# A change to a kernel

A Trainium2 kernel in raw Bass. Each change is traced through the code before it is run; then its result is given, and at the end why.

## The inputs

From the reference program:

~~~python
D_MODEL = 1024
BATCH = 1
SEQ = 512
DEPTH = 1
MIX_WIDTH = D_MODEL
DIFF_WIDTH = MIX_WIDTH // 2
RET_WIDTH = MIX_WIDTH - DIFF_WIDTH
N_DIFF_HEADS = 4
DIFF_V_DIM = DIFF_WIDTH // N_DIFF_HEADS
DIFF_QK_DIM = DIFF_V_DIM // 2
N_RET_HEADS = 4
RET_V_DIM = RET_WIDTH // N_RET_HEADS
RET_QK_DIM = RET_V_DIM // 2
DIFF_QK_COLS = N_DIFF_HEADS * 2 * DIFF_QK_DIM
RET_QK_COLS = N_RET_HEADS * RET_QK_DIM
SPLIT_SIZES = (DIFF_QK_COLS, DIFF_QK_COLS, DIFF_WIDTH, RET_QK_COLS, RET_QK_COLS, RET_WIDTH, RET_WIDTH)
SPLIT_POINTS = (512, 1024, 1536, 1792, 2048, 2560)
IN_COLS = 3072
ROPE_THETA = 500000.0
ROPE_FRACTION = 4
RET_THETA = 10000.0
Q_BLOCK = 128
RET_CHUNK = 128
N_KEYS = 128
N_EXPERTS = N_KEYS * N_KEYS
PEER_HEADS = 8
PEER_TOPK = 16
PEER_KEY_DIM = 256
PEER_TOKEN_BLOCK = 128
EPS = 1e-6
CONV_W = D_MODEL
CONV_K = 3
M_HEADS = 8
M_V = D_MODEL
M_DV = M_V // M_HEADS
M_DK = M_DV // 2
M_QK = M_HEADS * M_DK
QK_CONV_K = 4
CHUNK = 64
P_HEADS = 8
P_TOPK = 16
P_DQ = 256
def setup_inputs(seed=0):
    out = dict(first_inputs(seed))
    for name, value in second_inputs(seed + 1).items():
        if name != "x":
            out[name + "_2"] = value
    return out
def setup_inputs(seed=0):
    import zlib
    import numpy as np
    out = dict(_drawn_inputs(seed))
    spreads = {}
    factors = {'diff_lambda': 3.338,
     'norm1_pre_2': 3.222,
     'norm1_post_2': 4.41,
     'b_igate_2': 64.0,
     'mh_norm_w_2': 6.051,
     'norm2_post_2': 8.0}
    for name, (base, spread) in spreads.items():
        noise = np.random.default_rng([zlib.crc32(name.encode()), seed]).standard_normal(out[name].shape)
        drawn = base * np.exp(spread * noise) if base else spread * noise
        out[name] = __import__('jax').numpy.asarray(drawn.astype(out[name].dtype))
    for name, factor in factors.items():
        out[name] = (out[name] * factor).astype(out[name].dtype)
    return out
~~~

## The kernel

This version passes the check below. Parts that the changes do not touch are left out, as marked.

~~~python
from contextlib import ExitStack
import numpy as np
import concourse.bass as bass
from concourse import mybir
F32 = mybir.dt.float32
BF16 = mybir.dt.bfloat16
U32 = mybir.dt.uint32
ALU = mybir.AluOpType
ACT = mybir.ActivationFunctionType
AX = mybir.AxisListType.X
P = 128
D = 1024
T = 512
TB = T // P
DC = D // P
# ... lines 16 to 20 left out
PH = 8
HP = 2 * PH
NK = 128
K = 16
SLOTS = PH * K
PAIR = 2
SLAB = DC * 512
HALF = SLAB // 2
GB = 2
RING = 6
GROUP = RING // 2
# ... lines 32 to 34 left out
ROUNDS = 4
DT = (TB - GB) * P
TILES = NK
BODY = 4
CK = 32
CHUNKS = NK // CK
STEPS = CK // BODY
TG = 8
PARTS = 3
SGROUPS = DT // TG
RGROUPS = SGROUPS // ROUNDS
ON_DVE = 3
TURN = 16
# ... lines 48 to 62 stand in the diff
S_O2 = S_V2 + N_V
S_BR = S_O2 + N_O
S_OUT2 = S_BR + N_BR
S_WQ2 = S_OUT2 + N_OUT2
S_EXP2 = S_WQ2 + N_WQ + N_Z
N_SLABS = S_EXP2 + N_EXP
# ... lines 69 to 73 left out
class Count:
    def __init__(self, eng, sem):
        self.eng, self.sem, self.n = eng, sem, 0
    def inc(self, ins):
        self.n = self.n + 1
        return ins.then_inc(self.sem, 1)
    def wait(self):
        self.eng.wait_ge(self.sem, self.n)
def build(nc, d, out):
    with ExitStack() as ctx:
        def sb(name, shape, dt=F32):
            return ctx.enter_context(nc.sbuf_tensor(name, shape, dt))
        def ps(name, shape):
            return ctx.enter_context(nc.psum_tensor(name, shape, F32))
        def sem(name):
            return ctx.enter_context(nc.semaphore(name))
        x_res = sb("x_res", [P, TB, D])
        xn = sb("xn", [P, TB, D])
        hT = sb("hT", [P, DC, T])
        wring = sb("wring", [P, PAIR, SLAB])
        NRING, NSPREAD = RING * 2 * D, 2 * DT * CK
        ring = sb("ring", [P, NRING + NSPREAD])
        ident = sb("ident_sb", [P, P])
        tri = sb("tri_sb", [P, P])
        iota2 = sb("iota2", [P, NK, 2], BF16)
        zeros = sb("zeros", [1, P + 512], BF16)
        stat = sb("stat", [P, 192])
        eid = sb("eid", [P, SLOTS, GB], U32)
        gate = sb("gate", [P, SLOTS, GB])
        keys = sb("keys", [P, 2, DT], BF16)
        parts = sb("parts", [P, DT // 2, PARTS, 2], BF16)
# ... lines 105 to 111 stand in the diff
        coef = sb("coef", [P, RING])
        proj = ps("proj", [P, 4, 512])
        tps = ps("tps", [P, 2, 512])
        obk = ps("obk", [P, 2, 512])
        def part(t, at, n):
            return t[:, at:at + n]
        rows = part(ring, 0, NRING).rearrange("p (r n) -> p r n", r=RING)
        spread = part(ring, NRING, NSPREAD).rearrange("p (k t n) -> p k t n", k=2, t=DT)
        work = part(ring, 16384, 8192)
# ... lines 121 to 131 left out
        dv = part(ring, 6144, 2048).rearrange("p (b n) -> p b n", b=TB)
# ... lines 133 to 152 left out
        aT = part(work, 3072, 1024).rearrange("p (k n) -> p k n", k=2)
        rP = part(work, 4096, 4096).rearrange("p (k j n) -> p k j n", k=2, j=TB)
# ... lines 155 to 159 left out
        LONG, SHORT = 4, 4
# ... lines 161 to 172 left out
        half_u = part(small, 256, 2 * TB * K).bitcast(U32).rearrange("p (b c k) -> p b c k", b=TB, c=2)
        half_b = part(small, 384, TB * K).bitcast(BF16)
        tops = part(ring, NRING + 4096, 1024).rearrange("p (b g k) -> p b g k", b=TB, g=HP)
# ... lines 176 to 183 stand in the diff
        vaug = part(ring, 0, TB * MH * (P + 1)).rearrange("p (b h n) -> p b h n", b=TB, h=MH)
        yaT = part(ring, 4128, 4096).rearrange("p (c t) -> p c t", c=DC)
        qT2 = part(ring, 8224, 2048).rearrange("p (c t) -> p c t", c=4)
        kT2 = part(ring, 10272, 2048).rearrange("p (c t) -> p c t", c=4)
        mixT = part(ring, 8224, 4096).rearrange("p (c t) -> p c t", c=DC)
        ymT = part(ring, 0, 4096).rearrange("p (c t) -> p c t", c=DC)
# ... lines 190 to 222 left out
        ccol = part(stat, 84, 8)
        in_x, in_cst, in_g1, in_blk1 = sem("in_x"), sem("in_cst"), sem("in_g1"), sem("in_blk1")
        in_keys, in_bias, in_late, in_conv = sem("in_keys"), sem("in_bias"), sem("in_late"), sem("in_conv")
        in_lstm, in_mhg, in_post, stored = sem("in_lstm"), sem("in_mhg"), sem("in_post"), sem("stored")
        in_mod1, in_mod2, in_last, ada_stored = sem("in_mod1"), sem("in_mod2"), sem("in_last"), sem("ada_stored")
        slab = [sem(f"slab{q}") for q in range(2 * PAIR)]
        row = [sem(f"row{r}") for r in range(RING)]
        mm_done, mm_free = sem("mm_done"), sem("mm_free")
        tr_done, tr_free = sem("tr_done"), sem("tr_free")
        rms_done, xn_ready, x_ready = sem("rms_done"), sem("xn_ready"), sem("x_ready")
        rotated, lam_arg, lam_exp = sem("rotated"), sem("lam_arg"), sem("lam_exp")
        dec_arg, dec_done = sem("dec_arg"), sem("dec_done")
        sc_done, sc_max, sc_exp, a_ready = sem("sc_done"), sem("sc_max"), sem("sc_exp"), sem("a_ready")
        o_done, o_free, hn_arg, hn_done = sem("o_done"), sem("o_free"), sem("hn_arg"), sem("hn_done")
        rs_done, rp_ready, mix_ready = sem("rs_done"), sem("rp_ready"), sem("mix_ready")
        key_done, key_free = sem("key_done"), sem("key_free")
        g_arg, g_exp, eid_ready, idx_ready = sem("g_arg"), sem("g_exp"), sem("eid_ready"), sem("idx_ready")
        dot_done, gelu_done, coef_done = sem("dot_done"), sem("gelu_done"), sem("coef_done")
        choice_set, hot1_set, hot_ready = sem("choice_set"), sem("hot1_set"), sem("hot_ready")
        away_set, hot2_ready = sem("away_set"), sem("hot2_ready")
        spread_done, spread_free = sem("spread_done"), sem("spread_free")
        z_done, z_act, coef_t_ready = sem("z_done"), sem("z_act"), sem("coef_t_ready")
        slot_free, acc_done, acc_free = sem("slot_free"), sem("acc_done"), sem("acc_free")
        zeros_set, out_ready, paced = sem("zeros_set"), sem("out_ready"), sem("paced")
        c_silu, c_copied, qk_conv, qk_ready = sem("c_silu"), sem("c_copied"), sem("qk_conv"), sem("qk_ready")
        v_ones, if_done, if_act, ln_done = sem("v_ones"), sem("if_done"), sem("if_act"), sem("ln_done")
        rows_ready, cols_done, cols_ready, nm_done = sem("rows_ready"), sem("cols_done"), sem("cols_ready"), sem("nm_done")
        w_arg, w_exp, p_ready, num_done, num_free = (sem("w_arg"), sem("w_exp"), sem("p_ready"), sem("num_done"),
# ... lines 251 to 256 stand in the diff
        def in_pairs(t):
            return t.rearrange("p (t u) -> p t u", u=2)
        def out_row(tb):
            return hT[:, 2 * tb:2 * tb + 2, :]
# ... lines 261 to 272 left out
        def _(sp):
            sp.dma_start(x_res[:, :, :], d["x"].rearrange("(b p) n -> p b n", p=P)).then_inc(in_x, 16)
            def quarter(q):
                return wring[:, q // 2, q % 2 * HALF:(q % 2 + 1) * HALF]
            for q in range(2 * PAIR):
                sp.dma_start(quarter(q), d["slabs"][q]).then_inc(slab[q], 16)
            def reload(first, n, whole):
                with sp.Fori(0, n // PAIR) as it:
                    pair = it + first // PAIR
# ... lines 282 to 291 stand in the diff
            reload(S_WQ2, N_WQ + N_Z + N_EXP - PAIR, False)
            with sp.Fori(0, TB) as tb:
# ... lines 294 to 318 left out
        def _(pe):
# ... lines 320 to 330 left out
            def half_landed(q, pair):
                pe.wait_ge(slab[q], pair * 16 + 16)
            def bank_free(job):
                pe.wait_ge(mm_free, job + 1)
            def token_major(first, n, lhs):
                with pe.Fori(0, n // PAIR) as it:
                    pair = it + first // PAIR
                    for k in range(PAIR):
                        half_landed(2 * k, pair)
                        for tb in range(TB):
# ... lines 341 to 346 left out
                            m.then_inc(mm_done, 1)
            def transposed_tile(k, j, rhs):
                for c in range(DC):
                    at = (j * DC + c) * P
                    m = pe.matmul(proj[:, j, :], wring[:, k, at:at + P], rhs[:, c, :],
                                  start=(c == 0), stop=(c == DC - 1))
                m.then_inc(mm_done, 1)
            def all_read(first):
                pe.wait_ge(mm_free, 4 * first + 4)
            def transposed(first, n, rhs):
                with pe.Fori(0, n // PAIR) as it:
                    pair = it + first // PAIR
# ... lines 359 to 372 left out
            token_major(S_IN1, 4, hT)
            turn_staged(0, 0)
            turn_staged(1, 1)
            token_major(S_IN1 + 4, 2, hT)
# ... lines 377 to 383 stand in the diff
                    pe.wait_ge(sc_exp, n - 1)
                for m in range(2):
                    q = slice(QK * m, QK * m + QK)
                    s = pe.matmul(proj[:, 2 * (n % 2) + m, :], dqT[q, h, tb * P:(tb + 1) * P], dkT[q, h, :],
# ... lines 388 to 390 left out
                pe.wait_ge(a_ready, n + 1)
                transposes(TR_A + n, [atile[:, n % 2, c * P:(c + 1) * P] for c in range(4)])
            def weigh(n):
                h, tb = units[n]
                pe.wait_ge(tr_free, TR_A + n + 1)
# ... lines 396 to 402 stand in the diff
            for n in range(1, len(units) + 2):
                if n < len(units):
                    scores(n)
                if n >= 2:
# ... lines 407 to 412 stand in the diff
                q = slice(QK * (h % 2), QK * (h % 2) + QK)
                for j in range(TB):
                    if h:
                        pe.wait_ge(rp_ready, TB * (h - 1) + j + 1)
                    pe.matmul(proj[:, j, :], rqkT[q, 2 + h // 2, j * P:(j + 1) * P], rqkT[q, h // 2, :],
                              start=True, stop=True).then_inc(rs_done, 1)
# ... lines 419 to 428 stand in the diff
                if h < H:
# ... lines 430 to 437 stand in the diff
                pe.wait_ge(in_keys, 16 * (layer + 1))
                with pe.Fori(0, PH // 2) as it:
                    pair = it + first // PAIR
                    def key_scores(g):
                        pe.wait_ge(mm_free, pair * 8 + (4 * (g // 2) + g % 2 + 1 + 4))
                        pe.wait_ge(key_free, it * 4 + (layer * HP + g + 1))
                        bank = tps if g < 2 else obk
# ... lines 445 to 448 left out
                    for a in range(2):
                        half_landed(2 * a, pair)
                        for j in range(2):
                            bank_free(pair * 8 + (4 * a + j))
                            transposed_tile(a, j, hT)
                        half_landed(2 * a + 1, pair)
                        for j in range(2):
# ... lines 456 to 467 stand in the diff
                    if t % 2 == 0:
                        half_landed(n // 2 % 4, n // 8)
                    bank_free(n)
                    expert_tile(n // 4 % 2, n % 4)
            def sub_keys(it, g):
                return subk[:, bass.ds(it * 4 + g, 1), :].rearrange("p g n -> p (g n)")
            def clear_sum(start):
                for c in range(2 * (TB - GB)):
# ... lines 476 to 493 stand in the diff
                pe.wait_ge(spread_free, grp + 1)
                for t in range(TG):
                    for c in range(PARTS):
                        m = pe.matmul(tps[:, k, t * CK:(t + 1) * CK], hot2[:, k, t, :], hot1[:, c, k, t // 2, :, t % 2],
                                      start=(c == 0), stop=(c == PARTS - 1))
                m.then_inc(spread_done, 1)
            def choices(layer, job):
                pe.wait_ge(key_free, layer * HP + HP + 4)
                pe.wait_ge(choice_set, layer + 1)
                for b in range(TB - GB):
# ... lines 504 to 519 stand in the diff
                        spread_group(n + (layer * CHUNKS + c) * SGROUPS, j % 2)
                def dots_tile(tile, j):
                    k, at = j // 2, (j % 2) * HALF
                    pe.wait_ge(z_act, tile + (layer * (TILES - CK) - CK - 1 + 4))
                    for c in range(DC):
                        m = pe.matmul(obk[:, j % 2, 0:DT], wring[:, k, at + c * P:at + (c + 1) * P], hT[:, c, GB * P:T],
                                      start=(c == 0), stop=(c == DC - 1))
                    m.then_inc(z_done, 1)
                def sum_tile(tile, j, k, at, jobs):
# ... lines 529 to 534 left out
                    m.then_inc(mm_done, jobs)
# ... lines 536 to 546 left out
                for c in range(1, CHUNKS):
                    def step(it, last):
                        pair = it + (first + CK // BODY) // PAIR + (c - 1) * STEPS
# ... lines 550 to 563 left out
                clear_sum(False).then_inc(acc_done, 1)
            norm_transposes(TR_F1, xn, xn_ready, TB, 1)
            pe.wait_ge(tr_free, TR_F1 + 8)
# ... lines 567 to 576 stand in the diff
            all_read(S_CONV)
            transposed(S_CONV, N_CONV, hT)
            all_read(S_QK2)
            transposed(S_QK2, N_QK, hT)
            all_read(S_V2)
            token_major(S_V2, N_V, hT)
# ... lines 583 to 597 left out
            def gate_rows(h):
                if h >= 2:
                    pe.wait_ge(w_arg, TB * (h - 1))
                pe.matmul(tps[:, h % 2, :], sel[0:MH, h, :], mrow[0:MH, 3, :], start=True, stop=True).then_inc(nm_done, 1)
# ... lines 602 to 608 left out
            def lstm_values(h):
# ... lines 610 to 612 left out
                for b in range(TB):
                    for s in range(b + 1):
                        at = sum(T - P * u for u in range(s)) + (b - s) * P
# ... lines 616 to 632 left out
            with pe.Fori(0, N_BR // PAIR) as it:
                pair = it + S_BR // PAIR
# ... lines 635 to 640 left out
            all_read(S_OUT2)
            pe.wait_ge(mixT_ready, DC)
            token_major(S_OUT2, N_OUT2, mixT)
            norm_transposes(TR_F2, xn, xn_ready, 3 * TB, 1)
            pe.wait_ge(tr_free, TR_F2 + 8)
# ... lines 646 to 652 stand in the diff
            steps = Count(act, act_s)
            for t, n in ((gain1, "attn_norm_g"),):
                act.dma_start(t, d[n]).then_inc(in_g1, 16)
            for t, n in ((ident[:, :], "ident"), (iota, "iota")):
                act.dma_start(t, d[n]).then_inc(in_cst, 16)
            for t, n in ((rope, "rope"), (part(work, 5120, 2 * NTOE), "dist"), (diffg, "diff_norm_g"),
                         (retg, "ret_norm_g"), (lamp, "diff_lambda"), (rdec, "ret_log_decay"), (ccol, "c_2"),
                         (gain2, "ffn_norm_g")):
                act.dma_start(t, d[n]).then_inc(in_blk1, 16)
# ... lines 662 to 669 left out
            def turned(job, n, dst):
                for j in range(n):
                    act.wait_ge(tr_done, job + j + 1)
                    act.activation(dst(j), tps[:, (job + j) % 2, :].rearrange("p (c t) -> p c t", c=4),
                                   ACT.Copy).then_inc(tr_free, 1)
            def norm_turned(job, t):
                turned(job, 2 * TB, lambda j: t[:, 4 * (j % 2):4 * (j % 2) + 4, (j // 2) * P:(j // 2 + 1) * P])
            def take(s, tb, dst, func):
                act.wait_ge(mm_done, 4 * s + tb + 1)
                act.activation(dst, proj[:, tb, :], func).then_inc(mm_free, 1)
# ... lines 680 to 684 left out
            for tb in range(TB):
                take(1, tb, stg[:, 1, tb, :], ACT.Copy)
            for tb in range(TB):
                take(2, tb, dv[:, tb, :], ACT.Copy)
            turned(TR_QK, 4, lambda j: dqT[:, :, j * P:(j + 1) * P])
            for tb in range(TB):
                take(3, tb, stg[:, 0, tb, :], ACT.Copy)
# ... lines 692 to 697 stand in the diff
            act.wait_ge(lam_arg, 1)
            act.activation(lam[:, 2:4], lam[:, 0:2], ACT.Exp).then_inc(lam_exp, 1)
# ... lines 700 to 711 left out
            def a_turned(n):
                act.wait_ge(tr_done, TR_A + n + 1)
                if n >= 2:
                    act.wait_ge(o_done, n - 1)
                act.activation(aT[:, n % 2, :], tps[:, (TR_A + n) % 2, :], ACT.Copy).then_inc(tr_free, 1)
# ... lines 717 to 723 stand in the diff
                if 2 <= n < H * TB + 2:
                    a_turned(n - 2)
                if n >= 3:
                    o_taken(n - 3)
            for h in range(H):
# ... lines 729 to 741 stand in the diff
                        act.wait_ge(mm_done, it * 8 + (4 * first + j + 1))
                        g, t = 2 * (j // 4) + j % 4, 2 * (j // 4) + j % 4 - 2
                        if j % 4 < 2:
                            act.wait_ge(key_done, it * 4 + (layer * HP + g + 1))
                            act.activation(qT[:, g, :], proj[:, j % 4, :], ACT.Copy).then_inc(mm_free, 1)
                        else:
                            act.activation(first_z[:, bass.ds(it * 4 + t, 1), :].rearrange("p i t -> p (i t)"),
                                           proj[:, j % 4, 0:DT], func).then_inc(mm_free, 1)
            def more_gelus(first, a, b, func):
                for t in range(a, b):
                    n = 4 * first + 2 * HP + t - HP
                    act.wait_ge(mm_done, n + 1)
                    act.activation(first_z[:, t, :], proj[:, n % 4, 0:DT], func).then_inc(mm_free, 1)
# ... lines 755 to 760 left out
            def spread_take(layer, c, g, k, token):
                act.wait_ge(spread_done, g + ((layer * CHUNKS + c) * SGROUPS + 1 + 2))
                act.activation(spread[:, c % 2, bass.ds(token, TG), :], tps[:, k, 0:TG * CK].rearrange("p (t n) -> p t n", t=TG),
                               ACT.Copy).then_inc(spread_free, 1)
            def hot2_group(layer, c, g, k, token, of):
# ... lines 766 to 771 left out
                at = slice(of.start, of.stop)
                act.activation(hot2[:, k, at, :], hot2[:, k, at, :], ACT.Relu, bias=1.0, scale=-1.0).then_inc(hot2_ready, 1)
            def tile_gelu(layer, tile, j, func):
# ... lines 775 to 786 stand in the diff
                more_gelus(first, HP, LATE - 2, func)
                gates(layer)
                more_gelus(first, LATE - 2, LATE, func)
                for b in range(TB - GB):
                    act.wait_ge(tr_done, job + b + 1)
                    bank = tps[:, (job + b) % 2, :].rearrange("p (c t) -> p c t", c=4)
# ... lines 793 to 799 stand in the diff
                        n = it * RGROUPS + g
                        token = it * (RGROUPS * TG) + g * TG
# ... lines 802 to 815 stand in the diff
                    if c:
                        act.wait_ge(coef_t_ready, layer * TILES + c * CK + 2)
                    if c + 1 == CHUNKS:
                        late_loads(layer)
                    for tile in range(CK):
                        it, j = divmod(tile, TURN)
# ... lines 822 to 842 left out
                    act.dma_start(late[:, 0, :], ada(5, 1)).then_inc(in_last, 16)
                    act.dma_start(late[:, 1, :], d["norm2_post_2"]).then_inc(in_last, 16)
# ... lines 845 to 852 stand in the diff
            rms(x_res, lambda tb: act.wait_ge(x_ready, tb + 1))
            act.dma_start(convw, d["conv_w"]).then_inc(in_conv, 16)
# ... lines 855 to 857 left out
            norm_turned(TR_N2, hT)
            for j in range(DC):
                job = 4 * S_CONV + 3 * j
                act.wait_ge(mm_done, job + 1)
                if j >= 2:
                    act.wait_ge(mm_free, job - 3 + 4)
                act.activation(csb[:, j % 2, :], proj[:, job % 4, :], ACT.Copy).then_inc(c_copied, 1)
            act.wait_ge(mm_free, 4 * S_QK2 + 4)
            act.wait_ge(qk_conv, 1)
            def qk_silu(j):
                act.wait_ge(qk_conv, j + 2)
                act.activation((qT2 if j < 4 else kT2)[:, j % 4, :], ctmp[:, j % 2, :], ACT.Silu).then_inc(qk_ready, 1)
            for j in range(N_QK * 4):
                act.wait_ge(mm_done, 4 * S_QK2 + j + 1)
                if j >= 2:
                    act.wait_ge(qk_conv, j)
                act.activation(cx[:, j % 2, 3:3 + T], proj[:, j % 4, :], ACT.Copy).then_inc(mm_free, 1)
# ... lines 875 to 877 left out
            for s in range(N_V):
                for tb in range(TB):
                    act.wait_ge(mm_done, 4 * (S_V2 + s) + tb + 1)
                    act.activation(vaug[:, tb, 4 * s:4 * s + 4, 0:P], proj[:, tb, :].rearrange("p (h n) -> p h n", h=4),
                                   ACT.Copy).then_inc(mm_free, 1)
# ... lines 883 to 892 left out
            for g, t in enumerate((acol, ecol)):
                act.activation(t, tps[:, g, 0:TB * MH].rearrange("p (b h) -> p b h", b=TB),
                               ACT.Copy).then_inc(cols_ready, 1)
# ... lines 896 to 901 left out
            for n in range(N_O * TB):
                act.wait_ge(mm_done, 4 * S_O2 + n + 1)
                if n >= 4:
                    act.wait_ge(ym_part, n - 3)
                act.activation(sig[:, n % 4, :], proj[:, n % 4, :], ACT.Sigmoid).then_inc(mm_free, 1)
            norm_turned(TR_YM, ymT)
            for n in range(2 * DC):
                act.wait_ge(mm_done, 4 * S_BR + 2 * n + 1)
                if n >= 4:
                    act.wait_ge(mixT_ready, (n - 4) // 2 + 1)
                act.activation(sig[:, n % 4, :], proj[:, (2 * n) % 4, :], ACT.Sigmoid).then_inc(g_sig, 1)
            act.wait_ge(mixT_ready, DC)
# ... lines 914 to 919 left out
            act.wait_ge(mm_free, 4 * S_WQ2 + 4)
# ... lines 921 to 932 left out
        def _(v):
            steps = Count(v, vec)
            def link(ins):
                steps.inc(ins)
                steps.wait()
# ... lines 938 to 941 left out
            for k, (s, n) in enumerate(((mm_free, 4), (key_done, 4), (key_free, 4), (slot_free, RING), (spread_done, 2),
                                        (spread_free, 2), (z_act, 4), (coef_t_ready, 2))):
                v.memset(zeros[:, 80 * k:80 * (k + 1)], 0.0).then_inc(s, n)
            v.wait_ge(in_cst, 32)
# ... lines 946 to 951 stand in the diff
                link(v.reciprocal(rstd, rstd))
            v.wait_ge(in_g1, 16)
            inverse_rms(1)
            for tb in range(TB):
                v.scalar_tensor_tensor(xn[:, tb, :], x_res[:, tb, :], rstd[:, tb:tb + 1], gain1,
                                       ALU.mult, ALU.mult).then_inc(xn_ready, 1)
            def rotate(n, s, src, half, cos, sin):
                v.wait_ge(mm_free, 4 * (s + 1) + 4)
# ... lines 960 to 968 left out
                v.tensor_tensor(x2, t[2], t[3], ALU.add).then_inc(rotated, 1)
                v.wait_ge(rotated, n + 1)
            v.wait_ge(in_blk1, 16 * 8)
# ... lines 972 to 983 left out
            for h in range(H):
                link(v.tensor_scalar(decay[:, h, :], dist[:, 0, :], lgam[:, h:h + 1], None, ALU.mult))
                v.scalar_tensor_tensor(decay[:, h, :], dist[:, 1, :], lgam[:, H + h:H + h + 1], decay[:, h, :],
                                       ALU.mult, ALU.add).then_inc(dec_arg, 1)
# ... lines 988 to 993 left out
            def mixed(n):
# ... lines 995 to 1001 left out
                v.scalar_tensor_tensor(atile[:, k, :], prob[:, k, 1, :], pinv[:, k, 1:2], atile[:, k, :],
                                       ALU.mult, ALU.add).then_inc(a_ready, 1)
# ... lines 1004 to 1008 left out
            for h in range(H):
# ... lines 1010 to 1012 left out
                for j in range(TB):
                    v.wait_ge(rs_done, TB * h + j + 1)
                    at = (TB - 1 - j) * P
# ... lines 1016 to 1020 left out
            v.wait_ge(o_free, H * TB)
            link(v.tensor_tensor(sq16, a, a, ALU.mult))
            v.tensor_reduce(st16, sq16, AX, ALU.add).then_inc(hn_arg, 1)
# ... lines 1024 to 1028 left out
            v.wait_ge(o_free, H * TB + H)
# ... lines 1030 to 1033 left out
            v.tensor_reduce(sv16, sq16, AX, ALU.add).then_inc(hn_arg, 1)
# ... lines 1035 to 1038 left out
            v.tensor_tensor(xn[:, :, 512:1024], xn[:, :, 512:1024], rg, ALU.mult).then_inc(mix_ready, 1)
# ... lines 1040 to 1049 left out
            def rank_keys(layer, g):
                bank = tps if g % 4 < 2 else obk
# ... lines 1052 to 1068 left out
            def choose(h):
                s = tops[:, :, 2 * h:2 * h + 2, :]
                c = cand
                for i0, i1, n in ((0, LONG, K), (LONG, K, SHORT)):
                    box = [P, TB, i1 - i0, n]
                    at = 0 if i0 == 0 else LONG * K
# ... lines 1075 to 1112 left out
            def chosen(layer):
                v.tensor_tensor(expg, best, best[:, :, :, 0:1].to_broadcast([P, TB, PH, K]), ALU.subtract).then_inc(g_arg, 1)
                v.scalar_tensor_tensor(eid.rearrange("p n b -> p b n"), choice[:, 0:GB, 0, :], float(NK), choice[:, 0:GB, 1, :],
                                       ALU.mult, ALU.add).then_inc(eid_ready, GB)
# ... lines 1117 to 1131 left out
            def row_coefs(layer, u, h, n=GROUP):
                at = slice(h * GROUP, h * GROUP + n)
# ... lines 1134 to 1137 left out
            def row_sums(layer, u, h, n=GROUP, first=0):
                v.wait_ge(coef_done, u * 2 + (layer * GROUPS + h + 1))
                for r in range(h * GROUP + first, h * GROUP + n):
                    v.wait_ge(slot_free, u * RING + (layer * GB * SLOTS + r - 1 + RING))
                    v.scalar_tensor_tensor(gathered[:, r % GB, :], rows[:, r, D:2 * D], coef[:, r:r + 1], gathered[:, r % GB, :],
                                           ALU.mult, ALU.add).then_inc(slot_free, 1)
            def gate_parts(job):
                for b in range(TB - GB):
                    at = slice(b * P, (b + 1) * P)
# ... lines 1147 to 1151 left out
            def hot_group(layer, c, g, k, token, pair, both=False):
                first = (layer * CHUNKS + c) * SGROUPS
                tok, pair = bass.ds(token, TG), bass.ds(pair, TG // 2)
# ... lines 1155 to 1164 left out
                v.tensor_tensor(hot1[:, :, k, :, :, :].rearrange("p c t n u -> p t c n u"), bcast(onehot1[:, k, :, :, :], 2, box),
                                bcast(parts[:, pair, :, :], 3, box), ALU.mult).then_inc(hot_ready, 1)
            def tile_coefs(layer, first, c, key, j):
                tile = key + c * CK
                if c:
                    v.wait_ge(z_act, tile + (layer * (TILES - CK) - CK + 1 + 4))
                v.wait_ge(mm_done, tile + (4 * first - 1) if c == 0 else tile * 2 + (4 * first - CK - 2))
# ... lines 1172 to 1175 left out
            def experts(layer, first, job):
# ... lines 1177 to 1185 left out
                with v.Fori(0, ROUNDS) as it:
                    for g in range(RGROUPS):
# ... lines 1188 to 1194 left out
                            row_coefs(layer, u, h)
                            row_sums(layer, u, h, 1)
                        else:
# ... lines 1198 to 1205 stand in the diff
                        v.wait_ge(mm_done, 4 * first + CK - 1)
                    with v.Fori(0, CK // TURN) as it:
                        for j in range(TURN):
                            tile = it * TURN + j
                            if c + 1 < CHUNKS:
# ... lines 1211 to 1223 left out
            for tb in range(TB):
# ... lines 1225 to 1230 left out
                else:
                    i.then_inc(mm_free, 4 * N_EXP // (TB - GB))
# ... lines 1233 to 1239 left out
            def modulated(scale, shift):
                for tb in range(TB):
                    link(v.scalar_tensor_tensor(xn[:, tb, :], x_res[:, tb, :], rstd[:, tb:tb + 1], scale,
                                                ALU.mult, ALU.mult))
                    v.tensor_tensor(xn[:, tb, :], xn[:, tb, :], shift, ALU.add).then_inc(xn_ready, 1)
# ... lines 1245 to 1248 left out
            for j in range(DC):
                job, k = 4 * S_CONV + 3 * j, j % 2
                v.wait_ge(c_copied, j + 1)
                v.wait_ge(mm_done, job + 2)
                v.tensor_tensor(cx[:, k, 2:2 + T], csb[:, k, :], proj[:, (job + 1) % 4, :], ALU.mult).then_inc(mm_free, 2)
                v.wait_ge(mm_free, job + 2 + 4)
# ... lines 1255 to 1258 left out
                v.wait_ge(mm_done, job + 3)
                v.tensor_tensor(yaT[:, j, :], ctmp[:, k, :], proj[:, (job + 2) % 4, :], ALU.mult).then_inc(mm_free, 1)
            v.wait_ge(mm_free, 4 * S_QK2 + 4)
            v.memset(cx[:, :, 0:3], 0.0).then_inc(qk_conv, 1)
            for j in range(N_QK * 4):
                k, w = j % 2, 24 + 4 * j
                v.wait_ge(mm_free, 4 * S_QK2 + j + 1 + 4)
# ... lines 1266 to 1297 left out
            def weighted(n):
                h, s = divmod(n, TB)
                at = sum(T - P * u for u in range(s))
# ... lines 1301 to 1335 left out
            for n in range(N_O * TB):
                s, tb = divmod(n, TB)
                c = slice(512 * s, 512 * (s + 1))
                v.wait_ge(mm_free, 4 * S_O2 + n + 1 + 4)
                v.tensor_tensor(hmw[:, tb, c], hmw[:, tb, c], sig[:, n % 4, :], ALU.mult).then_inc(ym_part, 1)
            for n in range(2 * DC):
                j, m = divmod(n, 2)
                v.wait_ge(g_sig, n + 1)
                v.wait_ge(mm_done, 4 * S_BR + 2 * n + 2)
                if n >= 4:
                    v.wait_ge(mixT_ready, (n - 4) // 2 + 1)
                v.tensor_tensor(sig[:, n % 4, :] if m else br1[:, j % 2, :], sig[:, n % 4, :], proj[:, (2 * n + 1) % 4, :],
                                ALU.mult).then_inc(mm_free, 2)
                if m:
                    v.wait_ge(mm_free, 4 * S_BR + 2 * n + 2 + 4)
                    v.tensor_tensor(mixT[:, j, :], br1[:, j % 2, :], sig[:, n % 4, :], ALU.add).then_inc(mixT_ready, 1)
# ... lines 1352 to 1356 left out
            for tb in range(TB):
                link(v.scalar_tensor_tensor(hmw[:, tb, :], hmw[:, tb, :], rstd[:, tb:tb + 1], mod2[:, 0, :], ALU.mult, ALU.mult))
                v.tensor_tensor(x_res[:, tb, :], x_res[:, tb, :], hmw[:, tb, :], ALU.add).then_inc(x_ready, 1)
# ... lines 1360 to 1364 left out
            for tb in range(TB):
# ... lines 1366 to 1370 left out
                v.tensor_tensor(x, x, out_row(tb), ALU.add).then_inc(out_ready, 1)
def by_rows(w):
    return w.reshape(DC, P, -1, 512).transpose(2, 1, 0, 3).reshape(-1, P, SLAB)
# ... lines 1374 to 1383 left out
def queries_and_tiles(wq, first):
    q = halves(by_tiles(columns(wq)))
    z = halves(first)
    mixed = np.stack([q, z[:len(q)]], axis=2).reshape(-1, P, SLAB)
    return np.concatenate([mixed, z[len(q):].reshape(-1, 2, P, HALF).transpose(0, 2, 1, 3).reshape(-1, P, SLAB)])
# ... lines 1389 to 1414 left out
def lay_out(inp):
# ... lines 1416 to 1420 left out
    br = [t for g1, wa, g2, wm in zip(columns(ga), columns(a["w_branch_a_2"][0]), columns(gm), columns(a["w_branch_m_2"][0]))
          for t in (g1, wa, g2, wm)]
# ... lines 1423 to 1429 stand in the diff
    d.update(
        x=a["x"][0], slabs=halves(slabs), c_2=np.ascontiguousarray(a["c_2"].reshape(DC, P).T),
        experts1=np.concatenate([a["peer_u"][0], a["peer_v"][0]], axis=1),
        experts2=np.concatenate([a["peer_u_2"][0], a["peer_v_2"][0]], axis=1),
        keys1=np.ascontiguousarray(a["peer_sub_keys"][0].reshape(HP, NK, P).transpose(2, 0, 1)),
        keys2=np.ascontiguousarray(a["peer_subkeys_2"][0].reshape(HP, NK, P).transpose(2, 0, 1)),
        b_ada_2=a["b_ada_2"].reshape(N_ADA, 2, 256),
# ... lines 1437 to 1456 left out
~~~

## The check

Each version is built for the chip and then run in the instruction-level simulator with its race detector on. The run must end, and the outputs must be finite and agree with the reference within bounds. A version can fail by a data race, a semaphore race, a deadlock, NaN or inf, wrong values, a read of memory that it has not written, or a refusal by the build. The simulator fills memory that was never written with NaN and refuses most reads of bytes that still belong to an earlier tile. The race detector takes semaphore waits and drains, with what follows from them, as order. Queue order serves between TensorE's matmuls and transposes, except in the row-tile case below; on another engine it does not order a compute instruction's write after an earlier compute instruction's read, whatever the distance. It also counts as data races, when nothing orders them, two engines on one PSUM bank and 32-partition quadrant, reads included; two matmuls from different row tiles of one tiling mode into one bank and quadrant; and two Pool instructions in which different Q7 cores both read or both write the same 16 partitions, the cores being counted from each operand's start partition. A wait on an engine's compute instruction covers its earlier compute instructions. Most reads of SBUF or PSUM bytes last written under another tensor's name are refused, padding included.

## Change 1, to the kernel above

~~~diff
--- before.py
+++ after.py
@@ -48,15 +48,18 @@
 PASS_UNITS = (3, 6, 5, 5)
 FIRST_UNIT = [ROUTED + ROUNDS + CK // TURN * sum(PASS_UNITS[:c]) for c in range(CHUNKS + 1)]
 assert FIRST_UNIT[CHUNKS] == UNITS and SGROUPS == BODY * STEPS
-ADA_AHEAD, ADA_ROUND = 0, 3
+ADA_DIFF = {1: (0, 1), 7: (2,), 13: (3,)}
+ADA_RET = {1: (4,), 2: (5,), 3: (6,)}
+ADA_LAST = (7, 8, 9, 10, 11)
+QUAD = 32
 N_IN1, N_OUT1, N_WQ, N_Z, N_ADA, N_CONV, N_QK, N_V, N_O, N_BR, N_OUT2 = 6, 2, 4, CK // 4, 12, 6, 2, 2, 2, 8, 2
 N_EXP = TILES // 2 - N_Z
-LATE = CK - 4
+LATE = CK - 2 * ROUNDS
 S_IN1 = 0
-S_OUT1 = S_IN1 + N_IN1
+S_ADA = S_IN1 + N_IN1
+S_OUT1 = S_ADA + N_ADA
 S_WQ1 = S_OUT1 + N_OUT1
-S_ADA = S_WQ1 + N_WQ + N_Z
-S_EXP1 = S_ADA + N_ADA
+S_EXP1 = S_WQ1 + N_WQ + N_Z
 S_CONV = S_EXP1 + N_EXP
 S_QK2 = S_CONV + N_CONV
 S_V2 = S_QK2 + N_QK
@@ -105,7 +108,8 @@
         away = sb("away", [P, DT])
         hot2 = sb("hot2", [P, 2, TG, NK], BF16)
         iotab = sb("iotab", [P, NK], BF16)
-        silz = sb("silz", [P, DC, 2 * N_ADA - 1])
+        silz = sb("silz", [P, DC, N_ADA - 1 + QUAD])
+        fold = sb("fold", [P, N_ADA])
         idx = sb("idx", [P, 2, RING], U32)
         dots = sb("dots", [P, RING])
         gelu = sb("gelu", [P, RING])
@@ -176,8 +180,9 @@
         expg = part(ring, NRING + 5120, TB * SLOTS).rearrange("p (b h k) -> p b h k", b=TB, h=PH)
         gsum = part(ring, NRING + 5632, TB * PH).rearrange("p (b h) -> p b h", b=TB)
         choice = part(ring, NRING + 6144, TB * 3 * SLOTS).rearrange("p (b c n) -> p b c n", c=3, n=SLOTS)
-        ada_bias = hT[0:N_ADA, 0:2, 0:256]
-        ada_rows = hT[0:N_ADA, 2:4, 0:256]
+        ada_parts = part(work, 4096, 512).rearrange("p (k n) -> p k n", k=2)
+        ada_bias = part(work, 4608, 512)[0:N_ADA, :].rearrange("p (k n) -> p k n", k=2)
+        ada_rows = part(work, 5120, 512)[0:N_ADA, :].rearrange("p (k n) -> p k n", k=2)
         late = part(ring, NRING, 2 * D).rearrange("p (k n) -> p k n", k=2)
         mod1 = part(ring, NRING + 2 * D, 2 * D).rearrange("p (k n) -> p k n", k=2)
         mod2 = part(ring, 24576, 3 * D).rearrange("p (k n) -> p k n", k=3)
@@ -251,6 +256,7 @@
                                                      sem("num_free"))
         ym_part, g_sig, mixT_ready = sem("ym_part"), sem("g_sig"), sem("mixT_ready")
         vec, act_s = sem("vec"), sem("act_s")
+        ada_held, ada_done = sem("ada_held"), sem("ada_done")
         ada_dram = nc.dram_tensor("ada_rows", (1, 6 * D), F32).ap()
         def peer_sum(tb):
             return gathered[:, tb, :].rearrange("p (k n) -> p k n", k=2) if tb < GB else proj[:, 2 * (tb - GB):2 * (tb - GB) + 2, :]
@@ -282,10 +288,10 @@
                     for q in range(2 * PAIR):
                         sp.wait_ge(mm_done, pair * 8 + (4 * (q // 2) + 4 if whole else 2 * q + 2))
                         sp.dma_start(quarter(q), d["slabs"][bass.ds(pair * 4 + (q + 4), 1)].rearrange("s p n -> (s p) n")).then_inc(slab[q], 16)
-            reload(S_IN1, N_IN1 + N_OUT1, True)
-            reload(S_WQ1, N_WQ + N_Z, False)
-            reload(S_ADA, N_ADA, True)
-            reload(S_EXP1, N_EXP + N_CONV + N_QK, False)
+            reload(S_IN1, N_IN1, True)
+            reload(S_ADA, N_ADA, False)
+            reload(S_OUT1, N_OUT1, True)
+            reload(S_WQ1, N_WQ + N_Z + N_EXP + N_CONV + N_QK, False)
             reload(S_V2, N_V + N_O, True)
             reload(S_BR, N_BR, False)
             reload(S_OUT2, N_OUT2, True)
@@ -377,7 +383,17 @@
             turn_staged(2, 0)
             units = [(h, tb) for h in range(H) for tb in range(TB)]
             pe.wait_ge(tr_free, TR_QK + 12)
-            all_read(S_OUT1)
+            all_read(S_ADA)
+            def modulation(rows):
+                for n in rows:
+                    pair, k = divmod(S_ADA + n, PAIR)
+                    for half in range(2):
+                        half_landed(2 * k + half, pair)
+                        for c in range(4):
+                            at = (4 * half + c) * 512
+                            m = pe.matmul(obk[QUAD * c:QUAD * (c + 1), 1, :], silz[:, 4 * half + c, N_ADA - 1 - n:N_ADA - 1 - n + QUAD],
+                                          wring[:, k, at:at + 512], start=(n == half == 0), stop=(n + 1 == N_ADA and half == 1))
+                        m.then_inc(mm_done, 2)
             def scores(n):
                 h, tb = units[n]
                 if n >= 2:
@@ -396,7 +412,7 @@
                 if n >= 2:
                     pe.wait_ge(o_free, n - 1)
                 for c in range(TB):
-                    o = pe.matmul(obk[:, n % 2, 0:P], aT[:, n % 2, c * P:(c + 1) * P], dv[:, c, h * P:(h + 1) * P],
+                    o = pe.matmul(obk[:, 0, n % 2 * 256:n % 2 * 256 + P], aT[:, n % 2, c * P:(c + 1) * P], dv[:, c, h * P:(h + 1) * P],
                                   start=(c == 0), stop=(c == TB - 1))
                 o.then_inc(o_done, 1)
             scores(0)
@@ -407,6 +423,7 @@
                     turn(n - 2)
                 if n >= 3:
                     weigh(n - 3)
+                modulation(ADA_DIFF.get(n, ()))
             weigh(len(units) - 1)
             pe.wait_ge(sc_exp, len(units))
             def ret_scores(h):
@@ -419,10 +436,11 @@
             def ret_values(h):
                 n = len(units) + h
                 pe.wait_ge(rp_ready, TB * (h + 1))
-                pe.wait_ge(o_free, n - 1)
+                pe.wait_ge(o_free, n if h == 0 else n - 1)
+                bank = tps if h % 2 else obk
                 for i in range(TB):
                     for j in range(TB):
-                        o = pe.matmul(obk[:, n % 2, i * P:(i + 1) * P], rP[:, h % 2, j, i * P:(i + 1) * P],
+                        o = pe.matmul(bank[:, 0, i * P:(i + 1) * P], rP[:, h % 2, j, i * P:(i + 1) * P],
                                       rv[:, j, h * P:(h + 1) * P], start=(j == 0), stop=(j == TB - 1))
                 o.then_inc(o_done, 1)
             for h in range(H + 1):
@@ -430,8 +448,15 @@
                     ret_scores(h)
                 if h:
                     ret_values(h - 1)
+                modulation(ADA_RET.get(h, ()))
+            modulation(ADA_LAST)
             norm_transposes(TR_MIX, xn, mix_ready, 1, 0)
             pe.wait_ge(tr_free, TR_MIX + 8)
+            all_read(S_OUT1)
+            pe.wait_ge(in_bias, 16)
+            pe.matmul(obk[0:N_ADA, 0, :].rearrange("p (k n) -> p k n", k=2), fold[:, :], ada_parts, start=True, stop=False)
+            pe.matmul(obk[0:N_ADA, 0, :].rearrange("p (k n) -> p k n", k=2), ident[0:N_ADA, 0:N_ADA], ada_bias,
+                      start=False, stop=True).then_inc(ada_done, 1)
             token_major(S_OUT1, N_OUT1, hT)
             def route(layer, first):
                 all_read(first)
@@ -456,12 +481,13 @@
                             key_scores(2 * a + j)
                             bank_free(pair * 8 + (4 * a + 2 + j))
                             expert_tile(a, 2 + j)
-            def expert_tile(k, j):
-                for c in range(DC):
+            def expert_tile(k, j, of=range(DC)):
+                for c in of:
                     at = j * D + c * P
                     m = pe.matmul(proj[:, j, 0:DT], wring[:, k, at:at + P], hT[:, c, GB * P:T],
                                   start=(c == 0), stop=(c == DC - 1))
-                m.then_inc(mm_done, 1)
+                if c == DC - 1:
+                    m.then_inc(mm_done, 1)
             def more_tiles(first, a, b):
                 for t in range(a, b):
                     n = 4 * first + 2 * HP + t - HP
@@ -476,18 +502,6 @@
                     z = pe.matmul(proj[:, c, :], zeros[0:1, 0:P], zeros[0:1, P:P + 512], start=start,
                                   stop=not start, skip_group_check=True)
                 return z
-            def modulation(n, quarter):
-                pair, k = divmod(S_ADA + n, PAIR)
-                if quarter % 2 == 0:
-                    half_landed(2 * k + quarter // 2, pair)
-                for c in range(2 * quarter, 2 * quarter + 2):
-                    m = pe.matmul(proj[0:N_ADA, 0, :], silz[:, c, N_ADA - 1 - n:2 * N_ADA - 1 - n],
-                                  wring[:, k, c * 512:(c + 1) * 512], start=(n == 0 and c == 0), stop=False)
-                if quarter == 3 and n + 1 == N_ADA:
-                    m = pe.matmul(proj[0:N_ADA, 0, :].rearrange("p (k n) -> p k n", k=2), ident[0:N_ADA, 0:N_ADA], ada_bias,
-                                  start=False, stop=True)
-                if quarter == 3:
-                    m.then_inc(mm_done, 4)
             def spread_group(grp, k):
                 pe.wait_ge(hot_ready, grp + 1)
                 pe.wait_ge(hot2_ready, grp + 1)
@@ -504,16 +518,15 @@
                     transposes(job + b, [choice[:, GB + b, c, :] for c in range(3)])
             def experts(layer, first, job):
                 pe.wait_ge(tr_free, job + 2)
-                if layer == 0:
-                    for r in range(ROUNDS):
-                        for g in range(RGROUPS):
-                            spread_group(r * RGROUPS + g, g % 2)
-                            for n in range(4 * ADA_ROUND * g // RGROUPS, 4 * ADA_ROUND * (g + 1) // RGROUPS):
-                                modulation(ADA_AHEAD + r * ADA_ROUND + n // 4, n % 4)
-                else:
-                    with pe.Fori(0, ROUNDS) as it:
-                        for g in range(RGROUPS):
-                            spread_group(it * RGROUPS + (layer * CHUNKS * SGROUPS + g), g % 2)
+                for g in range(SGROUPS):
+                    t, quarter = LATE + g // 4, g % 4
+                    n = 4 * (first - N_WQ - N_Z) + HP + t
+                    if quarter == 0:
+                        if t % 2 == 0:
+                            half_landed(n // 2 % 4, n // 8)
+                        bank_free(n)
+                    expert_tile(n // 4 % 2, n % 4, range(2 * quarter, 2 * quarter + 2))
+                    spread_group(g + layer * CHUNKS * SGROUPS, g % 2)
                 def spread_step(it, c, j):
                     if c < CHUNKS:
                         n = it * BODY + j
@@ -567,10 +580,6 @@
             route(0, S_WQ1)
             more_tiles(S_WQ1, HP, LATE)
             choices(0, TR_T1)
-            more_tiles(S_WQ1, LATE, CK)
-            pe.wait_ge(c_silu, 1)
-            pe.wait_ge(in_bias, 16)
-            all_read(S_ADA)
             experts(0, S_EXP1, TR_T1)
             norm_transposes(TR_N2, xn, xn_ready, 2 * TB, 1)
             pe.wait_ge(tr_free, TR_N2 + 8)
@@ -646,7 +655,6 @@
             route(1, S_WQ2)
             more_tiles(S_WQ2, HP, LATE)
             choices(1, TR_T2)
-            more_tiles(S_WQ2, LATE, CK)
             experts(1, S_EXP2, TR_T2)
         @block.scalar
         def _(act):
@@ -692,6 +700,8 @@
             turned(TR_QK + 4, 4, lambda j: dkT[:, :, j * P:(j + 1) * P])
             for tb in range(TB):
                 take(4, tb, rv[:, tb, :], ACT.Copy)
+            act.wait_ge(in_blk1, 16 * 8)
+            act.activation(silz[:, :, N_ADA - 1], ccol, ACT.Silu).then_inc(c_silu, 1)
             for tb in range(TB):
                 take(5, tb, rg[:, tb, :], ACT.Silu)
             turned(TR_QK + 8, 4, lambda j: rqkT[:, :, j * P:(j + 1) * P])
@@ -717,7 +727,7 @@
             def o_taken(n):
                 h, tb = divmod(n, TB)
                 act.wait_ge(o_done, n + 1)
-                act.activation(xn[:, tb, h * P:(h + 1) * P], obk[:, n % 2, 0:P], ACT.Copy).then_inc(o_free, 1)
+                act.activation(xn[:, tb, h * P:(h + 1) * P], obk[:, 0, n % 2 * 256:n % 2 * 256 + P], ACT.Copy).then_inc(o_free, 1)
             for n in range(H * TB + 3):
                 if n < H * TB:
                     exps(n)
@@ -729,13 +739,19 @@
                 n = H * TB + h
                 act.wait_ge(o_done, n + 1)
                 act.activation(xn[:, :, 512 + h * P:512 + (h + 1) * P],
-                               obk[:, n % 2, :].rearrange("p (b n) -> p b n", b=TB), ACT.Copy).then_inc(o_free, 1)
+                               (tps if h % 2 else obk)[:, 0, :].rearrange("p (b n) -> p b n", b=TB), ACT.Copy).then_inc(o_free, 1)
+            act.dma_start(ada_bias, d["b_ada_2"]).then_inc(in_bias, 16)
             act.wait_ge(hn_arg, 1)
             root(st16, st16, P, hn_done)
             act.wait_ge(hn_arg, 2)
             root(sv16, sv16, P, hn_done)
+            act.wait_ge(mm_done, 4 * S_OUT1)
+            act.activation(ada_parts, obk[:, 1, :].rearrange("p (k n) -> p k n", k=2), ACT.Copy).then_inc(mm_free, 4 * N_ADA)
             norm_turned(TR_MIX, hT)
-            act.activation(silz[:, :, N_ADA - 1], ccol, ACT.Silu).then_inc(c_silu, 1)
+            act.wait_ge(ada_done, 1)
+            act.activation(ada_rows, obk[0:N_ADA, 0, :].rearrange("p (k n) -> p k n", k=2), ACT.Copy).then_inc(ada_held, 1)
+            act.wait_ge(ada_held, 1)
+            act.dma_start(ada_dram.rearrange("o (p k n) -> (o p) k n", p=N_ADA, k=2), ada_rows).then_inc(ada_stored, 16)
             def route(layer, first, func):
                 with act.Fori(0, PH // 2) as it:
                     for j in range(8):
@@ -775,12 +791,6 @@
                 act.wait_ge(z_done, tile + (layer * (TILES - CK) + 1 - CK))
                 act.wait_ge(coef_t_ready, tile + (layer * TILES + 1))
                 act.activation(act_z[:, j % 2, :], obk[:, j % 2, 0:DT], func).then_inc(z_act, 1)
-            def modulation():
-                act.wait_ge(mm_done, 4 * S_EXP1)
-                act.activation(ada_rows, proj[0:N_ADA, 0, :].rearrange("p (k n) -> p k n", k=2), ACT.Copy).then_inc(mm_free, 4 * N_ADA)
-                act.wait_ge(mm_free, 4 * S_EXP1 + 4)
-                act.dma_start(ada_dram.rearrange("o (p k n) -> (o p) k n", p=N_ADA, k=2), ada_rows).then_inc(ada_stored, 16)
-                act.wait_ge(ada_stored, 16)
             def ada(first, n):
                 return ada_dram[0:1, first * D:(first + n) * D].to_broadcast([P, n * D])
             def experts(layer, first, job, func):
@@ -793,7 +803,6 @@
                     act.activation(keys[:, :, b * P:(b + 1) * P], bank[:, 0:2, :], ACT.Copy)
                     act.activation(parts[:, b * P // 2:(b + 1) * P // 2, 0, :], in_pairs(bank[:, 2, :]), ACT.Copy)
                     act.activation(away[:, b * P:(b + 1) * P], bank[:, 1, :], ACT.Copy, scale=-1.0).then_inc(tr_free, 1)
-                more_gelus(first, LATE, CK, func)
                 act.wait_ge(tr_free, job + 2)
                 def spread_round(it, opening):
                     for g in range(RGROUPS):
@@ -802,14 +811,15 @@
                         hot2_group(layer, 0, n, g % 2, token, range(ON_DVE, TG))
                         if g or not opening:
                             spread_take(layer, 0, n - 1, (g + 1) % 2, token - TG)
+                        if g % 4 == 0 and (g or not opening):
+                            t = LATE + 2 * it + g // 4 - 1
+                            more_gelus(first, t, t + 1, func)
                         if g % 4 == 1:
                             row_gelu(layer, it + ROUTED, g // 4, func)
-                spread_round(0, True)
-                with act.Fori(0, ROUNDS - 1) as it:
-                    spread_round(it + 1, False)
+                for it in range(ROUNDS):
+                    spread_round(it, it == 0)
+                more_gelus(first, CK - 1, CK, func)
                 spread_take(layer, 0, SGROUPS - 1, (SGROUPS - 1) % 2, DT - TG)
-                if layer == 0:
-                    modulation()
                 for c in range(CHUNKS):
                     if c + 1 < CHUNKS:
                         hot2_group(layer, c + 1, 0, 0, 0, range(TG))
@@ -845,8 +855,8 @@
             rms(x_res, lambda tb: act.wait_ge(mm_free, 4 * (S_OUT1 + 1) + tb + 1 + 4))
             norm_turned(TR_F1, hT)
             act.dma_start(subk, d["keys1"]).then_inc(in_keys, 16)
+            act.wait_ge(ada_stored, 16)
             route(0, S_WQ1, ACT.Gelu)
-            act.dma_start(ada_bias, d["b_ada_2"]).then_inc(in_bias, 16)
             experts(0, S_WQ1, TR_T1, ACT.Gelu)
             rms(x_res, lambda tb: act.wait_ge(acc_free, tb + 1) if tb < GB else
                 act.wait_ge(mm_free, 4 * S_EXP1 + 4 * N_EXP // (TB - GB) * (tb - GB + 1) + 4))
@@ -946,6 +956,9 @@
             v.tensor_copy(iota2[:, :, :], bcast(iota, 2, [P, NK, 2]))
             v.tensor_copy(iotab[:, :], iota)
             v.memset(silz[:, :, :], 0.0)
+            link(v.tensor_tensor(fold[:, :], ident[:, 0:N_ADA], ident[:, QUAD:QUAD + N_ADA], ALU.add))
+            for q in (2, 3):
+                link(v.tensor_tensor(fold[:, :], fold[:, :], ident[:, q * QUAD:q * QUAD + N_ADA], ALU.add))
             v.memset(dots[:, :], 0.0).then_inc(zeros_set, 1)
             def inverse_rms(n):
                 v.wait_ge(rms_done, n)
@@ -1198,8 +1211,6 @@
                             row_sums(layer, u, h, 3, 1)
                 for c in range(CHUNKS):
                     v.wait_ge(spread_free, (layer * CHUNKS + c + 1) * SGROUPS + 2)
-                    if layer == c == 0:
-                        v.wait_ge(ada_stored, 16)
                     if c == 0:
                         v.wait_ge(mm_free, 4 * first + 4)
                     if c == 1:
@@ -1423,7 +1434,7 @@
     first1, rest1 = by_experts(a["peer_u"][0], a["peer_v"][0])
     first2, rest2 = by_experts(a["peer_u_2"][0], a["peer_v_2"][0])
     slabs = np.concatenate([
-        by_rows(a["w_in"][0]), by_rows(a["w_out"][0]), queries_and_tiles(a["peer_w_query"][0], first1), by_rows(a["w_ada_2"][0]),
+        by_rows(a["w_in"][0]), by_rows(a["w_ada_2"][0]), by_rows(a["w_out"][0]), queries_and_tiles(a["peer_w_query"][0], first1),
         rest1, by_tiles(conv), by_tiles(columns(q) + columns(k)), by_rows(v), by_rows(o), by_tiles(br), by_rows(a["w_out_2"][0]),
         queries_and_tiles(a["peer_wq_2"][0], first2), rest2])
     d = constants()
~~~

### Trace

1. Hunks in order.
- Constants: `S_ADA` becomes 6, `S_OUT1` 18, `S_WQ1` 20; `LATE` becomes 24; the `ADA_*` schedules and `QUAD = 32` are new.
- `silz` widens to 43 columns; `fold` [P, 12] is new.
- `ada_parts` is new, in `work` at 4096; `ada_bias` and `ada_rows` move into `work` at 4608 and 5120.
- Semaphores `ada_held` and `ada_done` are new; the slab reload order follows the new offsets.
- PE `modulation(rows)` writes `obk` bank 1 in four quadrants.
- `weigh` moves from `obk` bank n % 2 to bank 0, column n % 2 * 256.
- `ret_values` alternates `obk` bank 0 and `tps` bank 0, with an altered `o_free` wait for h = 0.
- Fold and bias matmuls go to `obk` bank 0; `expert_tile` is split in quarters between the spread groups.
- ACT: early Silu, `o_taken` from bank 0, the matching tps/obk reads, `ada_parts`, `ada_rows`, store, gelus in the spread rounds.
- DVE: builds `fold`, loses the `ada_stored` wait. Host: slab order.

2. Do the slab counts agree? `S_ADA + n` runs from 6 to 17. Each half gives `m.then_inc(mm_done, 2)`, so a slab gives 4, and mm_done ends at 24 + 48 = 72 = `4 * S_OUT1`. The reload with `whole` False waits `pair * 8 + 2 * q + 2`; for pair 3, q = 0 that is 26, reached by the first half of slab 6. For q = 3 it is 32, the second half of slab 7. The host concatenates `w_in`, `w_ada_2`, `w_out`, queries in the same order. `mm_free` gets `4 * N_ADA` = 48 from the `ada_parts` copy, so `all_read(S_OUT1)` at 76 closes on the preset 4 plus 72.

3. Is the modulation arithmetic right? For n = 0 the weights are columns 11 to 42, so column 11, the Silu value, lands in output row 0. For n = 5 the slice starts at 6 and the value lands in row 5; for n = 11 it starts at 0 and lands in row 11. The other columns are zero from the memset. `start=(n == half == 0)` is true for c = 0 to 3 at the first half only, each in its own 32-partition quadrant. The Trainium skill's PSUM page says the first matmul clears the bank only over the quadrants it writes, so the four groups are independent. They share one row tile (K = 128), so the row-tile rule does not bite. `fold` sums partitions r, 32 + r, 64 + r, 96 + r into row r. The values agree.

4. Is `silz` written before PE reads it? The explicit `c_silu` wait is gone from PE. However, PE waits `tr_free, TR_QK + 12`, given by ACT's `turned(TR_QK + 8, ...)`, which follows the Silu in ACT's program; a wait on an engine's compute instruction covers its earlier compute instructions. That closes it.

5. Does the `work` reuse collide with `rP`? `rP` covers 4096 to 8191. ACT issues the `ada_bias` load after waiting for `o_done` of the last ret unit, so all PE reads of `rP` are over, and DVE's writes precede those reads. The `ada_parts` copy stands later on ACT. No collision.

6. Now `weigh`. The lines are
`pe.wait_ge(tr_free, TR_A + n + 1)`, then `if n >= 2: pe.wait_ge(o_free, n - 1)`, then the matmuls into `obk[:, 0, n % 2 * 256:n % 2 * 256 + P]`.
ACT's reader is `o_taken(n)`: `act.wait_ge(o_done, n + 1)` and a copy from the same bank 0 slice, giving `o_free`. Before the change, neighbouring units lay in banks 0 and 1; now all lie in bank 0, at bytes 0 to 511 and 1024 to 1535 of 2048. Does the wait order `weigh(n)` after `o_taken(n - 1)`?

7. First trip. `weigh(1)` needs `tr_free` at `TR_A + 2`, that is `a_turned(1)`, and has no `o_free` wait. ACT at loop index 3 runs `exps(3)`, `a_turned(1)`, then `o_taken(0)`. So `a_turned(1)` releases PE while ACT's next instruction reads `obk[:, 0, 0:128]`, and PE writes `obk[:, 0, 256:384]`. Both touch all 128 partitions of bank 0.

8. Middle trip, n = 6. `weigh(6)` waits `o_free` at 5, which is `o_taken(0)` to `o_taken(4)`, and `tr_free` for `a_turned(6)`. `o_taken(5)` stands in ACT loop 8 after `a_turned(6)`. Nothing in these two waits covers it. The last trip, n = 15, waits `o_free` at 14, leaving `o_taken(14)` open.

9. Could an earlier PE wait order it indirectly? In PE's iteration 9, before `weigh(6)`, `scores(9)` waits `sc_exp` at 8, so `exps(7)` from ACT loop 7. `turn(7)` waits `a_ready` at 8, which comes from DVE for unit 7, needing exponentials of that unit, again ACT loop 7. The transposition of unit 7 can need at most the release of the `tps` bank by unit 5, as its own reader comes later. ACT's `o_taken(5)` is in loop 8, behind all of these. Parts of `mixed` and `transposes` are left out, but the printed waits supply no such order. In the other direction, `o_taken(5)` waits only `o_done` at 6, which `weigh(5)` gives; it does not hold back `weigh(6)`.

10. Is disjointness by columns enough? The Trainium skill's PSUM page states that a TensorE write and a ScalarE read of one bank and quadrant collide even at disjoint columns, and says to guard by bank and quadrant. The check counts two engines there as a data race. So the half-bank packing is faulty while `o_free, n - 1` stays.

11. Remaining places. `ret_values(0)` waits `o_free` at n = 16, so all diff units have been read. `ret_values(1)` writes `tps` bank 0 while ACT reads `obk`; `ret_values(2)` waits 17, freeing `obk` bank 0; `ret_values(3)` waits 18, freeing `tps`. Modulation stays in bank 1, read only after mm_done 72. The fold matmul follows all reads of bank 0 through `TR_MIX`, whose input `mix_ready` follows the last `o_free`.

12. Spread rounds: PE splits tile `LATE + g // 4` over four groups, finishing at group 4k + 3; ACT takes it at group 4k + 4, after `spread_take` of group 4k + 3. `bank_free(n)` needs the tile four earlier, already taken. SGROUPS = 32 gives 8 tiles, matching `CK - LATE`. The count closes without a cycle.

13. Forecast. Slab counts, values and waits for the new modulation hold. The packing of the diff outputs into one bank lets PE write `obk` bank 0 for unit n while ACT may still read unit n - 1 there, first at `weigh(1)` against `o_taken(0)`, in the first block. No other fault was found ahead of it, so a PSUM bank conflict is expected from the race detector.

Verdict before the run: it fails with a data race (chance of passing: 5 in 100).

### Result

The version failed with a data race.

~~~text
PsumBankConflict: PSUM bank conflict (core 0): PE WRITE(obk) and the earlier Activation READ(obk) both use PSUM bank 6, partitions 0-31, and nothing orders them: the earlier instruction is Activation instruction #78 and engine PE is only synchronized with Activation instructions through #77.
Prior Instruction I-6871 : ACT Activation wait:S[o_done]>=1 out=[dt.float32@xn_set:[[4096, 128], [1, 128]]] in=[dt.float32@obk_set:[[1024, 128], [1, 128]], 0, 1, 0] func=ActivationFunctionType.Copy  update:S[o_free]++1
Current Instruction I-1054 :  PE Matmult wait:S[tr_free]>=22 out=[dt.float32@obk_set+256:[[1024, 128], [1, 128]]] in=[dt.float32@ring_set+6144:[[28672, 128], [1, 128]], dt.float32@ring_set+19968:[[28672, 128], [1, 128]]] start_tensor_calc=True stop_tensor_calc=False tile_size=(128, 128) tile_position=(0, 0) 
~~~

## Trying a fix

Step 7 found this fault. PE's `tr_free` >= 22 is `TR_A + 2`, so the write at `obk+256` is `weigh(1)`; the read waiting `o_done` >= 1 is `o_taken(0)`, #78, just past #77. The same slip at every n needs `o_free` at n.

~~~diff
--- before.py
+++ after.py
@@ -410,6 +410,6 @@
                 h, tb = units[n]
                 pe.wait_ge(tr_free, TR_A + n + 1)
-                if n >= 2:
-                    pe.wait_ge(o_free, n - 1)
+                if n:
+                    pe.wait_ge(o_free, n)
                 for c in range(TB):
                     o = pe.matmul(obk[:, 0, n % 2 * 256:n % 2 * 256 + P], aT[:, n % 2, c * P:(c + 1) * P], dv[:, c, h * P:(h + 1) * P],
~~~

Unit n now starts only after `o_taken(n - 1)`. That copy stands in ACT loop n + 2 and needs only PE work through iteration n + 2, while `weigh(n)` stands in iteration n + 3, so no cycle arises. No count or space changes. The remaining risk is a later fault this one hid, such as `ada_bias` in `work` meeting DVE's left-out `sq16` placement; the printed modulation and expert waits otherwise close. Chance of passing: 80 in 100.

The patched version passed the check.

The run confirms that `o_free` at n closes the bank conflict without a deadlock; the patched version was not run on a chip. The patch cures the fault and gives up the overlap of `weigh(n)` with `o_taken(n - 1)`. "`weigh(n)` stands in iteration n + 3" is false for n = 15, since `weigh(len(units) - 1)` follows the loop. The worry about `sq16` was a guess at left-out lines; the check reported nothing there.

## Why change 1 failed

The deciding rule is that two engines on one PSUM bank and quadrant need an order, reads included. It stands in the check and the Trainium skill's PSUM page. Before the change, `obk[:, n % 2, 0:P]` put unit n - 1 in the other bank, so `o_free, n - 1` sufficed. That page measured TensorE writes against ScalarE reads at disjoint columns: error 1004 and mostly wrong reads.

On a chip. A chip would be harmed whenever the two accesses overlap; this kernel was not run on one.

The trace in hindsight. Steps 6 and 7 decided it, and step 10 supplied the bank rule. Recounted, these hold: 24 + 48 = 72 for `mm_done`, 72 + 4 = 76 for `all_read(S_OUT1)`, 32 groups for 8 late tiles, and `weigh(6)` waiting `o_free` at 5, which leaves `o_taken(5)` open.

Step 9 rested partly on the left-out lines of `mixed` and `transposes`; the message settles that doubt for the first pair. The modulation, `work` reuse, `ret_values` and spread rounds, traced in steps 2 to 5, 11 and 12, stand unchanged in the patched version, which passed. The order that step 12 gives, a late tile's gelu after the `spread_take` of the same tile's last group, is false for the last tile: `more_gelus(first, CK - 1, CK, func)` stands before `spread_take(layer, 0, SGROUPS - 1, ...)`. This does no harm, because PE finishes that tile before its last `spread_group`. The trace named no second fault, and the run of the patched version showed none.

To carry over. When a double buffer is moved from two PSUM banks into two column ranges of one bank, check that the writer is ordered, directly or through other waits, after the other engine's read of the immediately preceding unit, since disjoint columns do not separate engines within one bank and quadrant.
